# A change to a kernel

A Trainium2 kernel in raw Bass. Each change is traced through the code before it is run; then its result is given, and at the end why.

## The inputs

From the reference program:

~~~python
D_MODEL = 1024
BATCH = 1
SEQ = 512
DEPTH = 1
SSM_HEADS = 16
SSM_HEAD_DIM = 64
SSM_WIDTH = SSM_HEADS * SSM_HEAD_DIM
SSM_GROUPS = 2
SSM_STATE = 128
CONV_WIDTH = 4
CHUNK = 128
CONV_DIM = SSM_WIDTH + 2 * SSM_GROUPS * SSM_STATE
ATT_HEADS = 16
ATT_HEAD_DIM = 64
ATT_WIDTH = ATT_HEADS * ATT_HEAD_DIM
Q_BLOCK = 128
MIX_WIDTH = SSM_WIDTH + ATT_WIDTH
D_FF = 4 * D_MODEL
SPLITS = [SSM_WIDTH,
          SSM_WIDTH + CONV_DIM,
          SSM_WIDTH + CONV_DIM + SSM_HEADS,
          SSM_WIDTH + CONV_DIM + SSM_HEADS + ATT_WIDTH,
          SSM_WIDTH + CONV_DIM + SSM_HEADS + 2 * ATT_WIDTH,
          SSM_WIDTH + CONV_DIM + SSM_HEADS + 3 * ATT_WIDTH]
IN_COLS = SPLITS[-1] + ATT_HEADS
DEEPNORM_ALPHA = (2.0 * DEPTH) ** 0.25
DEEPNORM_BETA = (8.0 * DEPTH) ** -0.25
LN_EPS = 1e-5
RMS_EPS = 1e-5
CHUNK_2 = 64
N_PREV_CHUNKS = 8
BAND = N_PREV_CHUNKS + 1
D_MIX = D_MODEL
HEAD_DIM = 64
ATTN_WIDTH = D_MIX // 2
N_ATTN_HEADS = ATTN_WIDTH // HEAD_DIM
CONV_K = 3
def setup_inputs(seed=0):
    out = dict(first_inputs(seed))
    for name, value in second_inputs(seed + 1).items():
        if name != "x":
            out[name + "_2"] = value
    return out
def setup_inputs(seed=0):
    import zlib
    import numpy as np
    out = dict(_drawn_inputs(seed))
    spreads = {}
    factors = {'b_ada': 2.808,
     'conv_b': 8.0,
     'ssm_norm_w': 2.728,
     'ln1_b': 4.015,
     'ln2_b': 4.179,
     'q_norm_g_2': 8.0,
     'k_norm_g_2': 8.0,
     'rel_bias_2': 8.0}
    for name, (base, spread) in spreads.items():
        noise = np.random.default_rng([zlib.crc32(name.encode()), seed]).standard_normal(out[name].shape)
        drawn = base * np.exp(spread * noise) if base else spread * noise
        out[name] = __import__('jax').numpy.asarray(drawn.astype(out[name].dtype))
    for name, factor in factors.items():
        out[name] = (out[name] * factor).astype(out[name].dtype)
    return out
~~~

## The kernel

This version passes the check below. Parts that the changes do not touch are left out, as marked.

~~~python
from contextlib import ExitStack
import numpy as np
import concourse.bass as bass
from concourse import mybir
F32 = mybir.dt.float32
F32R = mybir.dt.float32r
ALU = mybir.AluOpType
ACT = mybir.ActivationFunctionType
AX = mybir.AxisListType.X
P = 128
S = 512
D = 1024
TB = S // P
KT = D // P
# ... lines 15 to 25 left out
FF = 4096
QUARTERS = FF // D
# ... lines 28 to 34 left out
U_XBC = 1
# ... lines 36 to 41 left out
U_WO2 = U_WO1 + 4
U_FF1 = U_WO2 + 4
QK_UNITS = tuple(range(U_QK, U_QK + 2)) + tuple(range(U_QK1, U_QK1 + 6))
U_QKV2 = U_FF1 + 8 * QUARTERS
U_CP = U_QKV2 + 6
U_WO3 = U_CP + 4
U_FF2 = U_WO3 + 4
UNITS = U_FF2 + 8 * QUARTERS
# ... lines 50 to 54 left out
N_FF1 = (6, 2)
N_QKV2 = (N_FF1[0] + 2 * QUARTERS, N_FF1[1] + 2 * QUARTERS)
N_WO3 = (N_QKV2[0] + 2, N_QKV2[1] + 1)
N_FF2 = (N_WO3[0] + 1, N_WO3[1] + 1)
P_WO2 = 1
P_FF1 = P_WO2 + 2
# ... lines 61 to 73 stand in the diff
XS_ORDER = (8, 9, 0, 2, 4, 6, 1, 3, 5, 7)
SSM_BANKS = (0, 1, 2, 3, 4, 5, 0, 1)
ADA_COL = 256
PT_BANKS = ((7, 2, 3), (1, 2, 3))
# ... lines 78 to 90 left out
        self.eng, self.sem, self.n, self.extra = eng, sem, 0, 0
# ... lines 92 to 95 left out
    def enter(self, i, per, first=0):
        self.start, self.per, self.extra = self.n, per, i * per - first * per
# ... lines 98 to 100 left out
def build(nc, x, c, w_ada, b_ada, w_in, conv_w, conv_b, dt_bias, a_log, d_skip, ssm_norm_w, f_bias,
# ... lines 102 to 104 left out
    with ExitStack() as ctx:
        def sb(name, shape, dt=F32):
            return ctx.enter_context(nc.sbuf_tensor(name, shape, dt))
        def sem(name):
            return ctx.enter_context(nc.semaphore(name))
        bank = [ctx.enter_context(nc.psum_tensor(f"bank{b}", [P, 512], F32)) for b in range(8)]
        raw = sb("raw", [P, 2, 2048])
        w_hi = sb("w_hi", [P, 2, 2048], F32R)
        w_lo = sb("w_lo", [P, 2, 2048], F32R)
# ... lines 114 to 116 left out
        a_hi, a_lo = [None] * 2, [None] * 2
        for n in (1, 0):
            a_hi[n], a_lo[n] = sb(f"a_hi{n}", [P, KT, S], F32R), sb(f"a_lo{n}", [P, KT, S], F32R)
        tmp = sb("tmp", [P, 2, S])
# ... lines 121 to 155 left out
        x1 = view(14336, TB, D)
        row = view(18432, 4, D)
        rl = view(0, 2, S)
        qkv2 = view(4096, 3, TB, 512)
# ... lines 160 to 168 left out
        ident = sb("ident", [P, P])
# ... lines 170 to 180 left out
        mod = sb("mod", [P, 80])
# ... lines 182 to 185 left out
        st = sb("st", [P, 16])
# ... lines 187 to 189 left out
        mv = sb("mv", [P, TB, 2])
        nhalf = sb("nhalf", [P, 64])
# ... lines 192 to 197 left out
        V_BADA, V_CONVW, V_CONVB, V_SSM = 0, 48, 96, 108
# ... lines 199 to 201 left out
        landed = [sem("landed0"), sem("landed1")]
        dt_hi_made, dt_made, x0_lo = sem("dt_hi_made"), sem("dt_made"), sem("x0_lo")
        w_hi_made, w_lo_made, ticks = sem("w_hi_made"), sem("w_lo_made"), sem("ticks")
        evac = [sem("evac0"), sem("evac1")]
        even_done = sem("even_done")
        turned = sem("turned")
        tile_made, a_hi_made, a_lo_made = sem("tile_made"), sem("a_hi_made"), sem("a_lo_made")
# ... lines 209 to 230 left out
        inv_made, inv_out, inv_in = sem("inv_made"), sem("inv_out"), sem("inv_in")
        band_hi, band_lo = sem("band_hi"), sem("band_lo")
        square_made, square_added, square_mm = sem("square_made"), sem("square_added"), sem("square_mm")
        s_mm, mx_made, p_made = sem("s_mm"), sem("mx_made"), sem("p_made")
# ... lines 235 to 241 stand in the diff
        rel_raw, ext_made = sem("rel_raw"), sem("ext_made")
        ext_out, rel_in, rel_made, pool_in = sem("ext_out"), sem("rel_in"), sem("rel_made"), sem("pool_in")
        rel_flip, bias_made = sem("rel_flip"), sem("bias_made")
        m_made, m_mm, out_sent = sem("m_made"), sem("m_mm"), sem("out_sent")
# ... lines 246 to 254 left out
        block = ctx.enter_context(nc.Block())
# ... lines 256 to 264 left out
        def pairs_loaded(u0):
            return sum(u <= u0 and u % 2 == u0 % 2 for u in QK_UNITS)
# ... lines 267 to 272 left out
        def own(half):
            return slice(HD * half, HD * half + HD)
        def other(half):
            return slice(HD - HD * half, P - HD * half)
        def by_query(features, side):
            return features.rearrange("p (q n) -> p q n", q=TB)[:, (slice(0, 4, 3), slice(1, 3))[side]]
# ... lines 279 to 284 stand in the diff
            return att[:, h // 2] if h < 16 else att2[:, h // 2 % 2]
        band_q, band_k = a_hi[1][:, 0:4].bitcast(F32), a_lo[1][:, 0:4].bitcast(F32)
        dt_hi = a_hi[1][:, 0].rearrange("p (k n) -> p k n", k=KT)
        dt_lo = a_lo[1][:, 0].rearrange("p (k n) -> p k n", k=KT)
        @block.sync
        def _(sp):
            def load(i, per, u0, src, k, split=True):
                if split and not (isinstance(i, int) and i * per + u0 < 3):
                    sp.wait_ge(w_lo_made, at(i, per, u0 - 1))
                sp.dma_start(raw[:, u0 % 2].rearrange("p (k n) -> p k n", k=k), src).then_inc(landed[u0 % 2], 16)
            def columns(i, per, u0, w, col, split=True):
                load(i, per, u0, w[:, :, bass.ds(col, 256)], 8, split)
# ... lines 297 to 337 left out
            def feed_forward(u0, w1, w2):
                with sp.Fori(0, QUARTERS) as i:
                    for b in range(4):
                        columns(i, 8, u0 + b, w1, at(i, D, 256 * b))
                    for b in range(4):
                        rows(i, 8, u0 + 4 + b, w2, at(i, 8, 4 * (b % 2)), 512 * (b // 2))
# ... lines 344 to 392 left out
        def _(pool):
            link = Link(pool, pool_link)
            def constants():
# ... lines 396 to 412 left out
                pool.memset(nhalf[:], -0.5).then_inc(consts, 1)
# ... lines 414 to 417 left out
            def inv_root(n, src, dst, scale, eps, signal, o=0):
                link(pool.tensor_scalar(st2[:, o:o + n], src, scale, eps, ALU.mult, ALU.add))
                pool.tensor_tensor(dst, st2[:, o:o + n], nhalf[:, 0:n], ALU.pow).then_inc(signal, 1)
            def head_root(n):
                pool.wait_ge(qk_sq, n + 1)
                part = head_rs[:, 32 * n:32 * n + 32]
                inv_root(32, part, part, 1.0 / HD, EPS2, qk_rs, 32 * n)
# ... lines 425 to 437 stand in the diff
            def save_rows():
                pool.wait_ge(scanned, 5)
                pool.dma_start(acs_d, dtf[0:16, 1, :]).then_inc(acs_out, 16)
                hi_part, rest = dtf[32:48, 3, :], dtf[32:48, 4, :]
                pool.wait_ge(w_lo_made, U_XBC + 5)
                pool.tensor_copy(hi_part.bitcast(F32R), dtf[32:48, 1, :]).then_inc(cum_hi, 1)
                pool.wait_ge(cum_hi, 1)
                pool.tensor_tensor(rest.bitcast(F32R), dtf[32:48, 1, :], hi_part, ALU.subtract).then_inc(cum_hi, 1)
                pool.wait_ge(cum_hi, 2)
                pool.dma_start(ncum_d[0], hi_part.bitcast(F32R)).then_inc(cum_out, 16)
                pool.dma_start(ncum_d[1], rest.bitcast(F32R)).then_inc(cum_out, 16)
# ... lines 449 to 490 left out
            def relative_mask():
                pool.wait_ge(rel_in, 32)
                pool.memset(relt[0:64, 0, :, 0:64], NEG).then_inc(rel_made, 1)
# ... lines 494 to 496 left out
            for part in range(4):
                if part % 2 == 0:
                    pool.wait_ge(w_hi_made, 1 + part // 2)
                cols = slice(512 * part, 512 * part + 512)
                ins = pool.tensor_tensor(w_lo[:, U_XBC % 2, cols], raw[:, U_XBC % 2, cols], w_hi[:, U_XBC % 2, cols].bitcast(F32), ALU.subtract)
# ... lines 502 to 516 left out
            def add_squares(pair):
                pool.wait_ge(square_made, pair + 1)
                if pair == 1:
                    ins = pool.tensor_tensor(square_sum, tmp[:, 0], tmp[:, 1], ALU.add)
                else:
                    pool.wait_ge(square_added, pair - 1)
                    ins = pool.tensor_tensor(square_sum, square_sum, tmp[:, pair % 2], ALU.add)
                ins.then_inc(square_added, 1)
# ... lines 525 to 537 left out
            lo(U_WO2)
            lo(U_WO2 + 1)
            rms_root(1, RMS_EPS)
            lo(U_WO2 + 2)
            load_row(1, ln1_g)
# ... lines 543 to 552 stand in the diff
                    for b in range(8):
                        lo(u0 + b + 2, i, 8)
# ... lines 555 to 573 stand in the diff
                pool.wait_ge(cp_read, 5 + n)
                link(pool.tensor_tensor(z, z, y, ALU.mult))
                link(pool.tensor_scalar(y, z, v1[:, V_CW2 + 4 + n:V_CW2 + 5 + n], None, ALU.mult))
                for lag in (1, 2):
                    w = v1[:, V_CW2 + 4 - 2 * lag + n:V_CW2 + 5 - 2 * lag + n]
                    link(pool.tensor_scalar(part[:, lag:], z[:, 0:S - lag], w, None, ALU.mult))
                    link(pool.tensor_tensor(y[:, lag:], y[:, lag:], part[:, lag:], ALU.add))
            def gate_conv(n):
                pool.wait_ge(cp_read, 7 + n)
                pool.wait_ge(a_lo_made, T_MIX + 2 + n)
                pool.tensor_tensor(tmp[:, 0], cp[:, 4 + n], cp[:, n], ALU.mult).then_inc(tile_made, 1)
            for u in range(U_CP, U_WO3):
# ... lines 586 to 595 left out
            pool.tensor_tensor(st[:, 12:16], st[:, 4:8], st[:, 4:8], ALU.mult).then_inc(r2_made, 1)
            feed_forward(U_FF2, 6)
        @block.scalar
        def _(act):
            link = Link(act, act_link)
            def hi(u0, i=0, per=0, late=0):
                act.wait_ge(landed[u0 % 2], at(i, 8 * per, 16 * (u0 // 2 + u0 % 2 + pairs_loaded(u0))))
                if not (isinstance(i, int) and i * per + u0 < 3):
                    act.wait_ge(ticks, at(i, 2 * per, 2 * u0 - 2 + late))
                act.activation(w_hi[:, u0 % 2], raw[:, u0 % 2], ACT.Copy).then_inc(w_hi_made, 1)
            def turned_hi(r0, buf, k, b, scale, bias=None):
                act.wait_ge(turned, r0 + k + 1)
                if bias is None:
                    act.activation(a_hi[buf][:, k], bank[b][:], ACT.Copy, scale=scale).then_inc(a_hi_made, 1)
# ... lines 610 to 616 stand in the diff
                    act.wait_ge(a_hi_made, t0 + k + 1)
                    if t0 + k >= 2:
                        act.wait_ge(a_lo_made, t0 + k - 1)
                    act.activation(tmp[:, k % 2], a_hi[buf][:, k].bitcast(F32), ACT.Identity, scale=-1.0, bias=bias(k)).then_inc(tile_made, 1)
                for k in range(KT):
                    turned_hi(r0, buf, k, k, scale(k), bias(k))
# ... lines 623 to 630 stand in the diff
                for t in range(TB):
                    act.wait_ge(after, n(t))
                    act.activation(junk, src[:, t], ACT.Square, accum_out=st[:, t:t + 1]).then_inc(y_sq, 1)
                    act.wait_ge(y_sq, 4 * turn + t + 1)
            def probabilities(h, src, dst):
                act.wait_ge(mx_made, h + 1)
                for q in range(TB):
                    n = (q + 1) * P
                    act.activation(dst[:, QO[q]:QO[q] + n], src(q), ACT.Exp, bias=mxs[:, h % 2, q:q + 1],
# ... lines 640 to 645 left out
            def fetch_inverse(h):
# ... lines 647 to 649 left out
                dst = inv_row if h < 16 else inv_row2
# ... lines 651 to 668 left out
            def feed_forward(u0, m0, n0, i, units):
                for b in range(2):
                    for j in range(4):
                        if j == 2:
                            hi(u0 + 2 * b + 2, i, 8)
                        elif b and j == 0:
                            hi(u0 + 3, i, 8)
                        k = 4 * b + j
                        act.wait_ge(ticks, at(i, 16, 2 * (u0 + 2 * b) + j + 1))
                        act.wait_ge(tile_made, at(i, 8, m0 + k - 1))
                        act.activation(rl[:, k % 2], bank[4 * b + j][:], ACT.Relu).then_inc(evac[b], 1)
                        act.wait_ge(evac[b], at(i, 8, 4 * n0[b] + j + 1))
                        act.activation(a_hi[1][:, k], rl[:, k % 2], ACT.Square).then_inc(a_hi_made, 1)
                for b in range(5, units):
                    hi(u0 + b, i, 8)
# ... lines 684 to 717 left out
            def copy_xs(m):
                b = XS_ORDER[m]
                act.wait_ge(xs_t, m + 1)
                dst = xs[:, b // 2, 512 * (b % 2):512 * (b % 2) + 512] if b < 8 else \
# ... lines 722 to 744 left out
            for n in range(CT):
                q = XBC_ORDER[n]
                act.wait_ge(ticks, 2 * U_XBC + n + 1)
                act.activation(xbc[:, q], bank[XBC_BANK[n % 4]][:], ACT.Identity, scale=v0[:, V_CONVW + 3 * CT + q:V_CONVW + 3 * CT + q + 1],
                               bias=v0[:, V_CONVB + q:V_CONVB + q + 1]).then_inc(tap_made, 1)
# ... lines 750 to 778 left out
            def split_hi(n, b):
# ... lines 780 to 783 left out
                for half in range(2):
                    first, second = (k_pair if n % 2 else q_pair)(pair, half)
# ... lines 786 to 811 left out
            def wo1_tile(n):
# ... lines 813 to 817 left out
                act.activation(yacc[:, t, 512 * half:512 * half + 512], bank[n % 2][:], ACT.Copy,
                               scale=st[:, 4 + t:5 + t]).then_inc(yacc_read, 1)
# ... lines 820 to 870 left out
            act.activation(st[:, 0:4], bank[2][:, 0:4], ACT.Copy).then_inc(y_sq, 4)
            act.wait_ge(ticks, 2 * U_WO1 + 7)
            hi(U_WO2)
            act.wait_ge(ticks, 2 * U_WO1 + 8)
            for n in (6, 7):
                wo1_tile(n)
            hi(U_WO2 + 1)
# ... lines 878 to 903 stand in the diff
            act.wait_ge(rel_flip, 1)
            for n in range(2):
                for half in range(2):
                    act.activation(relt[:, 1 - n, 4 * half:4 * half + 4].rearrange("p s k -> p (s k)"), bank[REL_BANKS[n][half]][:], ACT.Copy)\
                        .then_inc(bias_made, 1)
            hi(U_CP + 2)
            for n, band in enumerate((band_q, band_k)):
# ... lines 911 to 913 left out
            def mix_hi(j):
                act.wait_ge(tile_made, M_MIX + j + 1)
                act.activation(a_hi[1][:, MIX_K[j]], tmp[:, 0], ACT.Copy).then_inc(a_hi_made, 1)
            def band_high(pair):
                act.wait_ge(o_made, 16 + 2 * pair + 2)
                act.activation(a_hi[1][:, pair], att2[:, pair % 2], ACT.Copy).then_inc(band_hi, 1)
# ... lines 920 to 950 left out
            feed_forward(U_FF2, M_HID2, N_FF2, QUARTERS - 1, 8)
        @block.vector
        def _(dve):
            link = Link(dve, dve_link)
            def tile_lo(t0, m0, buf, k, i=0, per=0):
                dve.wait_ge(a_hi_made, at(i, per, t0 + 1))
                dve.tensor_tensor(a_lo[buf][:, k], tmp[:, m0 % 2], a_hi[buf][:, k].bitcast(F32), ALU.subtract)\
                    .then_inc(a_lo_made, 1)
            def tmp_free(t0, i=0, per=0):
                if not (isinstance(i, int) and i * per + t0 < 2):
                    dve.wait_ge(a_lo_made, at(i, per, t0 - 1))
            def split_affine(m0, buf, scale):
# ... lines 963 to 968 stand in the diff
                    dve.scalar_tensor_tensor(a_lo[buf][:, k0 + k], bank[banks[k]][:], scale(k), a_hi[buf][:, k0 + k].bitcast(F32),
                                             ALU.mult, ALU.subtract).then_inc(a_lo_made, 1)
            def maxima(h, src):
                if h:
                    dve.wait_ge(mx_made, h)
                for q in range(TB):
                    ins = dve.reduce_max(rinv[:, 0, q:q + 1], src(q), AX)
                link(ins)
# ... lines 977 to 990 left out
            def att_low(pair):
                dve.wait_ge(a_hi_made, T_ATT + pair + 1)
                dve.scalar_tensor_tensor(a_lo[0][:, pair], att[:, pair], v1[:, V_ATT + pair:V_ATT + pair + 1],
                                         a_hi[0][:, pair].bitcast(F32), ALU.mult, ALU.subtract).then_inc(a_lo_made, 1)
            def band_low(pair):
                dve.wait_ge(band_hi, pair + 1)
                dve.tensor_tensor(a_lo[1][:, pair], att2[:, pair % 2], a_hi[1][:, pair].bitcast(F32), ALU.subtract).then_inc(band_lo, 1)
            def half_stats(t, half):
                ins = dve.bn_stats(stat[:, 2 * t + half], x1[:, t, 512 * half:512 * half + 512])
                if half:
                    link(ins)
                    link(dve.bn_aggr(mv[:, t], stat[:, 2 * t:2 * t + 2].rearrange("p a b -> p (a b)")))
                    dve.tensor_scalar(mv[:, t, 1:2], mv[:, t, 1:2], LN_EPS, None, ALU.add).then_inc(ln_var, 1)
# ... lines 1004 to 1017 stand in the diff
                    dve.tensor_tensor(x1[:, t], x1[:, t], row[:, 2], ALU.add).then_inc(ln_made, 1)
            def wait_row(u0, p0, t, i=0, u_per=0, p_per=0):
                if t % 2 == 0:
                    dve.wait_ge(even_done, at(i, 2 * p_per, 2 * p0 + t // 2 + 1))
                else:
                    dve.wait_ge(ticks, at(i, 2 * u_per, 2 * u0 + 3 + t // 2))
            def feed_forward(u0, t0, m0, n0, p0, i, add):
                for b in range(2):
                    for j in range(4):
                        k = 4 * b + j
                        dve.wait_ge(evac[b], at(i, 8, 4 * n0[b] + j + 1))
                        tmp_free(t0 + k, i, 8)
                        dve.tensor_tensor(tmp[:, k % 2], rl[:, k % 2], rl[:, k % 2], ALU.mult).then_inc(tile_made, 1)
                        dve.wait_ge(tile_made, at(i, 8, m0 + k + 1))
                        tile_lo(t0 + k, m0 + k, 1, k, i, 8)
                for b in range(2):
                    for t in range(TB):
                        wait_row(u0 + 4 + 2 * b, p0 + b, t, i, 8, 2)
                        dve.wait_ge(evac[b], at(i, 8, 4 * (n0[b] + 1) + t))
                        add(b, t, slice(512 * b, 512 * b + 512))
            def weigh(acc, src, before, signal, middle=None, between=None):
# ... lines 1039 to 1041 left out
                for k in range(1, KT):
# ... lines 1043 to 1046 left out
                    ins = dve.scalar_tensor_tensor(acc, src(k), cact[:, k:k + 1], acc, ALU.mult, ALU.add)
# ... lines 1048 to 1054 left out
            def start():
# ... lines 1056 to 1067 left out
                for half in range(2):
                    cols = slice(1024 * half, 1024 * half + 1024)
# ... lines 1070 to 1079 left out
            def softplus(part):
# ... lines 1081 to 1099 left out
                else:
# ... lines 1101 to 1106 left out
                    for ch in range(TB):
                        cols = slice(ch * P, ch * P + P)
# ... lines 1109 to 1112 left out
            def convolve(n):
                q = XBC_ORDER[n]
                dve.wait_ge(tap_made, n + 1)
                for lag in (1, 2, 3):
                    w = V_CONVW + (3 - lag) * CT + q
                    ins = dve.scalar_tensor_tensor(xbc[:, q, lag:], bank[XBC_BANK[n % 4]][:, 0:S - lag], v0[:, w:w + 1],
# ... lines 1119 to 1137 left out
            def ssd():
# ... lines 1139 to 1160 left out
                for ch in range(TB):
# ... lines 1162 to 1169 left out
                    if ch:
                        for g in range(2):
                            part = slice(512 * g, 512 * g + 512)
                            d = e[:, 0, 8 * g:8 * g + 8].unsqueeze(2).broadcast_to([P, 8, HD])
                            ins = dve.tensor_tensor(by_head(off[:, part]), by_head(bank[2 + g][:]), d, ALU.mult)
                        link(ins)
                        link(dve.tensor_tensor(yc, off, yc, ALU.add))
                    for g in range(2):
                        part = slice(512 * g, 512 * g + 512)
                        dve.tensor_tensor(yc[:, part], bank[g][:], yc[:, part], ALU.add).then_inc(y_made, 1)
                    if ch < TB - 1:
                        if ch:
                            link(dve.tensor_tensor(by_head(prev), by_head(prev), per_head(e[:, 1]), ALU.mult))
                        for g in range(2):
                            part = slice(512 * g, 512 * g + 512)
# ... lines 1185 to 1224 left out
            def window_sums(n):
                src, at_ = cp[:, 6 + n], 0
                for lag in (1, 2) if n == 0 else (1, 2, 4, 8):
                    dst = cp[:, at_]
# ... lines 1229 to 1231 left out
            def pooling(n):
                u = cp[:, 6 + n]
                for po, place, w in ((0, 0, 2 if n == 0 else 8), (64, 1, 4 if n == 0 else 16)):
# ... lines 1235 to 1237 left out
                    ins = dve.scalar_tensor_tensor(u[h, 16:], cp[h, place, 16:], 1.0 / w, u[h, 16:], ALU.mult, ALU.subtract)
# ... lines 1239 to 1304 left out
            for t in range(TB):
                ins = dve.tensor_tensor(yacc[:, t], yacc[:, t], row[:, 0], ALU.mult)
            link(ins)
            dve.wait_ge(xre_in, 16)
            for t in range(TB):
                link(dve.scalar_tensor_tensor(yacc[:, t], xre[:, t], ALPHA, yacc[:, t], ALU.mult, ALU.add))
            dve.wait_ge(rs_made, 2)
            dve.wait_ge(g_made, 2)
            for half in range(2):
                for t in range(TB):
                    part = slice(512 * half, 512 * half + 512)
# ... lines 1316 to 1345 stand in the diff
            dve.wait_ge(ln_made, 4)
            for b in range(2):
                dve.wait_ge(evac[b], 4 * (N_FF1[b] + 2 * (QUARTERS - 1)))
            for t in range(TB):
# ... lines 1350 to 1357 stand in the diff
            def read_cp(n):
                dve.wait_ge(rrow_made, 1)
                dve.wait_ge(ticks, 2 * U_CP + n + 1)
                dve.tensor_tensor(cp[:, CP_ORDER[n]], bank[CP_BANKS[n % 2]][:], tmp[:, 1], ALU.mult).then_inc(cp_read, 1)
# ... lines 1362 to 1415 left out
            for half in range(2):
                for t in range(TB):
                    part = x1[:, t, 512 * half:512 * half + 512]
# ... lines 1419 to 1428 left out
        def _(pe):
            def three(out_, hi_a, lo_a, hi_b, lo_b, start, stop):
                pe.matmul(out_, hi_a, hi_b, start=start, stop=False)
                pe.matmul(out_, hi_a, lo_b, start=False, stop=False)
                return pe.matmul(out_, lo_a, hi_b, start=False, stop=stop)
# ... lines 1434 to 1463 left out
            def row_half(u0, b, s, act_buf, kk0, first, final, wait=None, i=0, per=0, ready=None):
# ... lines 1465 to 1467 left out
                for m, (k, t) in enumerate(order):
                    kk = kk0 + k
                    if wait and t == 0:
                        pe.wait_ge(a_lo_made, wait(kk))
                    if ready is not None and t == 0:
                        pe.wait_ge(ready, kk + 1)
                    a = slice(P * t, P * t + P)
                    w = slice(512 * k, 512 * k + 512)
                    last = three(bank[4 * s + t][:], a_hi[act_buf][:, kk, a], a_lo[act_buf][:, kk, a],
                                 w_hi[:, slot, w], w_lo[:, slot, w], first and k == 0, final and k == 3)
                    if m % 8 == 7:
                        last.then_inc(ticks, 1)
                    elif b == 1 and m % 8 == 3:
                        last.then_inc(even_done, 1)
            def row_pair(u0, s, n_use, act_buf, t0=None, i=0, per=0, uses=0, tstep=0):
                if n_use:
                    pe.wait_ge(evac[s], at(i, 4 * uses, 4 * n_use))
# ... lines 1485 to 1509 stand in the diff
                for n in (2 * d, 2 * d + 1):
                    if b == 0:
                        if d:
# ... lines 1513 to 1515 left out
                    for k in range(4):
                        a, w, kk = slice(P * (n % 4), P * (n % 4) + P), slice(512 * k, 512 * k + 512), 4 * b + k
                        last = three(bank[n % 2][:], a_hi[1][:, kk, a], a_lo[1][:, kk, a],
                                     w_hi[:, u % 2, w], w_lo[:, u % 2, w], kk == 0, kk == KT - 1)
                last.then_inc(ticks, 1)
# ... lines 1521 to 1527 left out
            def turn(src, n=KT, first=0, banks=range(KT)):
# ... lines 1529 to 1613 left out
            def products():
                pe.wait_ge(conv_act, 4)
                for b in range(2):
                    for k in range(4):
                        t, g = 2 * b + k // 2, k % 2
                        part = slice(P * t, P * t + P)
# ... lines 1620 to 1767 left out
            wo1_half(3, 1)
            pe.wait_ge(g_made, 4)
            pe.wait_ge(o_made, 16)
            pe.wait_ge(y_sq, 8)
# ... lines 1772 to 1788 stand in the diff
            for t in range(TB):
                last = pe.matmul(bank[4][:, P * t:P * t + P], st[:, 4 + t:5 + t].broadcast_to([P, P]), ident[:], start=True, stop=True)
            last.then_inc(rrow_mm, 1)
            pe.wait_ge(evac[0], 4 * N_WO3[0])
            def cp_tile(n):
                column_tile(U_CP + n // 2, n % 2, 0, bank[CP_BANKS[n % 2]][:])
            def cp_part(n, k0, k1):
                if k0 == 0:
                    if n % 2 == 0:
                        pe.wait_ge(w_lo_made, U_CP + n // 2 + 1)
                    if n in (4, 5):
                        pe.wait_ge(tile_made, M_MIX + n - 3)
# ... lines 1801 to 1804 left out
                if k1 == KT:
                    last.then_inc(ticks, 1)
# ... lines 1807 to 1879 left out
            pe.wait_ge(evac[1], 4 * N_FF2[1])
            turn(x1, 4, 0, N3_BANKS)
            row_half(U_WO3 + 2, 1, 0, 1, 0, False, True)
            pe.wait_ge(a_lo_made, T_N3 + 4)
            for t in range(TB):
                pe.wait_ge(evac[0], 4 * N_WO3[0] + t + 1)
                for k in range(4, KT):
# ... lines 1887 to 1893 stand in the diff
        "w_mlp1_2", "w_mlp2_2"]
def kernel(**inputs):
    import numpy as _np
    import concourse.bacc as _bacc
# ... lines 1898 to 1909 left out
~~~

## The check

Each version is built for the chip and then run in the instruction-level simulator with its race detector on. The run must end, and the outputs must be finite and agree with the reference within bounds. A version can fail by a data race, a semaphore race, a deadlock, NaN or inf, wrong values, a read of memory that it has not written, or a refusal by the build. The simulator fills memory that was never written with NaN and refuses most reads of bytes that still belong to an earlier tile. The race detector takes semaphore waits and drains, with what follows from them, as order. Queue order serves between TensorE's matmuls and transposes, except in the row-tile case below; on another engine it does not order a compute instruction's write after an earlier compute instruction's read, whatever the distance. It also counts as data races, when nothing orders them, two engines on one PSUM bank and 32-partition quadrant, reads included; two matmuls from different row tiles of one tiling mode into one bank and quadrant; and two Pool instructions in which different Q7 cores both read or both write the same 16 partitions, the cores being counted from each operand's start partition. A wait on an engine's compute instruction covers its earlier compute instructions. Most reads of SBUF or PSUM bytes last written under another tensor's name are refused, padding included.

## Change 1, to the kernel above

~~~diff
--- before.py
+++ after.py
@@ -61,13 +61,14 @@
 P_WO3 = P_FF1 + 2 * QUARTERS + 3
 P_FF2 = P_WO3 + 2
 T_H, T_SSM, T_ATT, T_X1 = 0, 8, 16, 24
-T_HID1 = 32
+T_HID1 = T_X1 + 16
 T_N2 = T_HID1 + 32
-T_MIX = T_N2 + 8
+T_MIX = T_N2 + 16
 T_N3 = T_MIX + 4
 T_HID2 = T_N3 + 8
-M_H, M_X1, M_HID1, M_N2, M_MIX, M_HID2 = 0, 8, 16, 48, 56, 60
-R_H, R_SSM, R_X1, R_N2, R_N3 = 0, 8, 16, 24, 32
+M_H, M_X1, M_HID1, M_N2, M_MIX, M_HID2 = 0, 8, 24, 56, 72, 76
+R_H, R_SSM, R_X1, R_N2, R_N3 = 0, 8, 16, 32, 48
+LN_ITEMS = [(pair, 4 * half + k) for half in range(2) for pair in range(2) for k in range(4)]
 XS_BANKS = (4, 5)
 XBC_BANK = (1, 2, 3, 0)
 XBC_ORDER = (8, 9, 10, 11, 0, 1, 2, 3, 4, 5, 6, 7)
@@ -235,7 +236,7 @@
         pt_t, pt_made, o_mm, o_made = sem("pt_t"), sem("pt_made"), sem("o_mm"), sem("o_made")
         rows_in, g_mm, g_made, xre_in, acc0 = sem("rows_in"), sem("g_mm"), sem("g_made"), sem("xre_in"), sem("acc0")
         cp_read, rrow_mm, rrow_made, r2_made, xhat_made = sem("cp_read"), sem("rrow_mm"), sem("rrow_made"), sem("r2_made"), sem("xhat_made")
-        ln_shift, xhat_last = sem("ln_shift"), sem("xhat_last")
+        ln_shift, xhat_last, lo_part = sem("ln_shift"), sem("xhat_last"), sem("lo_part")
         ln_var, ln_rs, ln_made, sum_made = sem("ln_var"), sem("ln_rs"), sem("ln_made"), sem("sum_made")
         band_in = [sem("band_in0"), sem("band_in1")]
         qk_sq, qk_rs, qk_made, q2_t, q2_made = sem("qk_sq"), sem("qk_rs"), sem("qk_made"), sem("q2_t"), sem("q2_made")
@@ -279,6 +280,12 @@
         def inverse_rows(h, side):
             rows_ = (inv_row if h < 16 else inv_row2)[own(h % 2)]
             return rows_.rearrange("p (n q) -> p q n", q=TB)[:, (slice(0, 4, 3), slice(1, 3))[side]]
+        def tokens(pair):
+            return slice(256 * pair, 256 * pair + 256)
+        def turned_item(pair, k):
+            return bank[4 + 2 * pair + k % 2][:, 256 * (k % 4 // 2):256 * (k % 4 // 2) + 256]
+        def rest_item(j):
+            return tmp[:, j // 2 % 2, 256 * (j % 2):256 * (j % 2) + 256]
         def value_out(side):
             return bank[3][own(side), 256:512].rearrange("p (q n) -> p q n", q=2)
         def att_pair(h):
@@ -425,13 +432,27 @@
             def rms_root(turn, eps):
                 pool.wait_ge(y_sq, 4 * turn + 4)
                 inv_root(4, st[:, 0:4], st[:, 4:8], 1.0 / D, eps, rs_made)
-            def ln_root(turn):
-                for t in range(TB):
-                    pool.wait_ge(ln_var, 4 * turn + t + 1)
-                    pool.tensor_tensor(st[:, 8 + t:9 + t], mv[:, t, 1:2], nhalf[:, 0:1], ALU.pow).then_inc(ln_rs, 1)
-            def lo(u0, i=0, per=0):
+            def ln_root(turn, t):
+                pool.wait_ge(ln_var, 4 * turn + t + 1)
+                pool.tensor_tensor(st[:, 8 + t:9 + t], mv[:, t, 1:2], nhalf[:, 0:1], ALU.pow).then_inc(ln_rs, 1)
+            def both_parts(u0):
+                pool.wait_ge(landed[u0 % 2], 16 * (u0 // 2 + u0 % 2 + pairs_loaded(u0)))
+                pool.wait_ge(ticks, 2 * u0 - 2)
+                for part in range(4):
+                    cols = slice(512 * part, 512 * part + 512)
+                    ins = pool.tensor_copy(w_hi[:, u0 % 2, cols], raw[:, u0 % 2, cols])
+                    if part == 3:
+                        ins.then_inc(w_hi_made, 1)
+                        pool.wait_ge(w_hi_made, u0 + 1)
+                    else:
+                        link(ins)
+                    ins = pool.tensor_tensor(w_lo[:, u0 % 2, cols], raw[:, u0 % 2, cols], w_hi[:, u0 % 2, cols].bitcast(F32), ALU.subtract)
+                    ins.then_inc(lo_part if part < 3 else w_lo_made, 1)
+            def lo(u0, i=0, per=0, turn=None):
                 pool.wait_ge(w_hi_made, at(i, per, u0 + 1))
                 for part in range(4):
+                    if part == 3 and turn is not None:
+                        ln_root(turn, 0)
                     cols = slice(512 * part, 512 * part + 512)
                     last = pool.tensor_tensor(w_lo[:, u0 % 2, cols], raw[:, u0 % 2, cols], w_hi[:, u0 % 2, cols].bitcast(F32), ALU.subtract)
                 last.then_inc(w_lo_made, 1)
@@ -543,10 +564,10 @@
             load_row(2, ln1_b)
             pool_weights()
             lo(U_WO2 + 3)
-            lo(U_WO2 + 4)
-            ln_root(0)
-            pool.wait_ge(xhat_last, 2)
-            lo(U_FF1 + 1)
+            lo(U_WO2 + 4, turn=0)
+            for t in range(1, TB):
+                ln_root(0, t)
+            both_parts(U_FF1 + 1)
             pool.memset(yacc, 0.0).then_inc(acc0, 1)
             def feed_forward(u0, n_last):
                 with pool.Fori(0, QUARTERS - 1) as i:
@@ -555,19 +576,20 @@
                 for b in range(n_last):
                     lo(u0 + 8 * (QUARTERS - 1) + b + 2)
             relative_tiles()
-            feed_forward(U_FF1, 7)
-            ln_root(1)
-            pool.wait_ge(xhat_last, 4)
-            relative_mask()
-            lo(U_QKV2 + 1)
+            feed_forward(U_FF1, 6)
+            lo(U_QKV2, turn=1)
+            for t in range(1, TB):
+                ln_root(1, t)
             load_row(1, ln2_g)
             load_row(2, ln2_b)
+            both_parts(U_QKV2 + 1)
+            relative_mask()
             lo(U_QKV2 + 2)
             rms_root(2, EPS2)
             lo(U_QKV2 + 3)
+            lo(U_QKV2 + 4)
             head_root(0)
-            for u in range(U_QKV2 + 4, U_CP):
-                lo(u)
+            lo(U_QKV2 + 5)
             head_root(1)
             def short_conv(n):
                 z, y, part = cp[:, 2 + n], cp[:, 4 + n], view(1536, S)
@@ -610,7 +632,7 @@
                 else:
                     act.activation(a_hi[buf][:, k], bank[b][:], ACT.Identity, scale=scale, bias=bias).then_inc(a_hi_made, 1)
             def normalize(turn, t):
-                act.wait_ge(ln_shift, 3 * turn + t + 1)
+                act.wait_ge(ln_shift, 2 * turn + t + 1)
                 act.activation(x1[:, t], x1[:, t], ACT.Identity, scale=st[:, 8 + t:9 + t], bias=st2[:, 4 + t:5 + t]).then_inc(xhat_made, 1)
             def turned_affine(r0, t0, buf, scale, bias):
                 def rest(k):
@@ -623,8 +645,21 @@
                     if k:
                         rest(k - 1)
                 rest(KT - 1)
-            def read_rows(u0, s, dst, scale=None):
-                for t in range(TB):
+            def affine_items(r0, t0, scale, bias, js):
+                def rest(j):
+                    pair, k = LN_ITEMS[j]
+                    act.wait_ge(a_hi_made, t0 + j + 1)
+                    act.wait_ge(a_lo_made, t0 + max(j - 3, 0))
+                    act.activation(rest_item(j), a_hi[0][:, k, tokens(pair)].bitcast(F32), ACT.Identity, scale=-1.0, bias=bias(k)).then_inc(tile_made, 1)
+                for j in js:
+                    pair, k = LN_ITEMS[j]
+                    act.wait_ge(turned, r0 + j // 4 * 4 + 3 + j % 2)
+                    if j % 4 >= 2:
+                        act.wait_ge(a_lo_made, t0 + j - 1)
+                    act.activation(a_hi[0][:, k, tokens(pair)], turned_item(pair, k), ACT.Identity, scale=scale(k), bias=bias(k)).then_inc(a_hi_made, 1)
+                    rest(j)
+            def read_rows(u0, s, dst, scale=None, ts=range(TB)):
+                for t in ts:
                     act.wait_ge(ticks, 2 * u0 + 3 + t // 2)
                     act.activation(dst(t), bank[4 * s + t][:], ACT.Copy, scale=scale(t) if scale else 1.0).then_inc(evac[s], 1)
             def squares(turn, src, junk, after, n):
@@ -878,26 +913,29 @@
             hi(U_WO2 + 2)
             hi(U_WO2 + 3)
             hi(U_WO2 + 4)
-            for t in range(TB - 1):
+            for t in range(2):
                 normalize(0, t)
-            hi(U_FF1 + 1)
-            turned_affine(R_X1, T_X1, 0, lambda k: mod[:, 48 + k:49 + k], lambda k: mod[:, 56 + k:57 + k])
+            affine_items(R_X1, T_X1, lambda k: mod[:, 48 + k:49 + k], lambda k: mod[:, 56 + k:57 + k], range(16))
             with act.Fori(0, QUARTERS - 1) as i:
                 feed_forward(U_FF1, M_HID1, N_FF1, i, 10)
             feed_forward(U_FF1, M_HID1, N_FF1, QUARTERS - 1, 9)
-            for t in range(TB - 1):
+            for t in range(2):
                 normalize(1, t)
-            hi(U_QKV2 + 1)
-            turned_affine(R_N2, T_N2, 0, lambda k: mod[:, 64 + k:65 + k], lambda k: mod[:, 72 + k:73 + k])
+            for js in (range(12), range(12, 16)):
+                affine_items(R_N2, T_N2, lambda k: mod[:, 64 + k:65 + k], lambda k: mod[:, 72 + k:73 + k], js)
+                if js[0] == 0:
+                    hi(U_QKV2 + 2)
             junk = view(10240, D)
-            hi(U_QKV2 + 2)
             squares(2, x1, junk, ln_made, lambda t: 4 + t + 1)
+            hi(U_QKV2 + 3)
             act.wait_ge(rs_made, 3)
             for n in range(3):
                 if n:
-                    hi(U_QKV2 + 2 * n + 1)
                     hi(U_QKV2 + 2 * n + 2)
-                read_rows(U_QKV2 + 2 * n, n % 2, lambda t: qkv2[:, n, t], lambda t: st[:, 4 + t:5 + t])
+                for pair in range(2):
+                    if n == 1 and pair:
+                        hi(U_QKV2 + 5)
+                    read_rows(U_QKV2 + 2 * n, n % 2, lambda t: qkv2[:, n, t], lambda t: st[:, 4 + t:5 + t], (2 * pair, 2 * pair + 1))
             act.wait_ge(rrow_mm, 1)
             act.activation(tmp[:, 1], bank[4][:], ACT.Copy).then_inc(rrow_made, 1)
             hi(U_CP + 1)
@@ -963,6 +1001,10 @@
                 for k in range(KT):
                     dve.wait_ge(tile_made, m0 + k + 1)
                     dve.scalar_tensor_tensor(a_lo[buf][:, k], bank[k][:], scale(k), tmp[:, k % 2], ALU.mult, ALU.add).then_inc(a_lo_made, 1)
+            def split_item(j, m0, scale):
+                pair, k = LN_ITEMS[j]
+                dve.wait_ge(tile_made, m0 + j + 1)
+                dve.scalar_tensor_tensor(a_lo[0][:, k, tokens(pair)], turned_item(pair, k), scale(k), rest_item(j), ALU.mult, ALU.add).then_inc(a_lo_made, 1)
             def split_turned(t0, buf, scale, banks, k0=0):
                 for k in range(len(banks)):
                     dve.wait_ge(a_hi_made, t0 + k + 1)
@@ -1004,14 +1046,24 @@
             def shift(turn, t):
                 dve.wait_ge(ln_rs, 4 * turn + t + 1)
                 dve.scalar_tensor_tensor(st2[:, 4 + t:5 + t], mv[:, t, 0:1], -1.0, st[:, 8 + t:9 + t], ALU.mult, ALU.mult).then_inc(ln_shift, 1)
-            def normalize_last(turn):
-                t = TB - 1
-                dve.wait_ge(ln_rs, 4 * turn + TB)
-                for half in range(2):
-                    part = x1[:, t, 512 * half:512 * half + 512]
-                    dve.tensor_scalar(part, part, mv[:, t, 0:1], st[:, 8 + t:9 + t], ALU.subtract, ALU.mult).then_inc(xhat_last, 1)
+            def normalize_half(turn, t, half):
+                dve.wait_ge(ln_rs, 4 * turn + t + 1)
+                part = x1[:, t, 512 * half:512 * half + 512]
+                dve.tensor_scalar(part, part, mv[:, t, 0:1], st[:, 8 + t:9 + t], ALU.subtract, ALU.mult).then_inc(xhat_last, 1)
+            def last_tokens(turn, m0, scale):
+                split_item(0, m0, scale)
+                half_stats(TB - 1, 1)
+                split_item(1, m0, scale)
+                normalize_half(turn, 2, 0)
+                normalize_half(turn, 3, 0)
+                split_item(2, m0, scale)
+                split_item(3, m0, scale)
+                normalize_half(turn, 2, 1)
+                normalize_half(turn, 3, 1)
+                for j in range(4, 16):
+                    split_item(j, m0, scale)
             def gain(turn):
-                dve.wait_ge(turned, (R_X1, R_N2)[turn] + 8)
+                dve.wait_ge(turned, (R_X1, R_N2)[turn] + 16)
                 dve.wait_ge(rows_in, 32 * turn + 32)
                 for t in range(TB):
                     link(dve.tensor_tensor(x1[:, t], x1[:, t], row[:, 1], ALU.mult))
@@ -1316,30 +1368,31 @@
                     wait_row(U_WO2 + 2 * half, P_WO2 + half, t)
                     dve.scalar_tensor_tensor(x1[:, t, part], bank[4 * half + t][:], st[:, 4 + t:5 + t], row[:, 0, part],
                                              ALU.mult, ALU.mult).then_inc(evac[half], 1)
-                    if half and t >= 2:
-                        shift(0, 2 * t - 4)
+                    if half and t == 2:
+                        shift(0, 1)
                     dve.wait_ge(evac[half], 4 * N_WO2[half] + t + 1)
                     dve.tensor_tensor(x1[:, t, part], x1[:, t, part], yacc[:, t, part], ALU.add).then_inc(sum_made, 1)
-                    if half and t == 2:
-                        shift(0, 1)
+                    if half and t == 1:
+                        shift(0, 0)
                     dve.wait_ge(sum_made, 4 * half + t + 1)
-                    half_stats(t, half)
-            normalize_last(0)
-            split_affine(M_X1, 0, lambda k: mod[:, 48 + k:49 + k])
+                    if not half or t < TB - 1:
+                        half_stats(t, half)
+            last_tokens(0, M_X1, lambda k: mod[:, 48 + k:49 + k])
             gain(0)
             dve.wait_ge(acc0, 1)
             def accumulate(b, t, part):
                 dve.tensor_tensor(yacc[:, t, part], bank[4 * b + t][:], yacc[:, t, part], ALU.add).then_inc(evac[b], 1)
             def accumulate_last(b, t, part):
                 dve.tensor_tensor(x1[:, t, part], bank[4 * b + t][:], row[:, 3, part], ALU.mult).then_inc(evac[b], 1)
-                if b and t >= 2:
-                    shift(1, 2 * t - 4)
+                if b and t == 2:
+                    shift(1, 1)
                 dve.wait_ge(evac[b], 4 * (N_FF1[b] + 2 * QUARTERS - 1) + t + 1)
                 dve.tensor_tensor(x1[:, t, part], x1[:, t, part], yacc[:, t, part], ALU.add).then_inc(sum_made, 1)
-                if b and t == 2:
-                    shift(1, 1)
+                if b and t == 1:
+                    shift(1, 0)
                 dve.wait_ge(sum_made, 8 + 4 * b + t + 1)
-                half_stats(t, b)
+                if not b or t < TB - 1:
+                    half_stats(t, b)
             with dve.Fori(0, QUARTERS - 1) as i:
                 feed_forward(U_FF1, T_HID1, M_HID1, N_FF1, P_FF1, i, accumulate)
             dve.wait_ge(g_made, 4)
@@ -1350,8 +1403,7 @@
                 link(dve.tensor_tensor(yacc[:, t], yacc[:, t], row[:, 3], ALU.mult))
                 link(dve.scalar_tensor_tensor(yacc[:, t], x1[:, t], ALPHA, yacc[:, t], ALU.mult, ALU.add))
             feed_forward(U_FF1, T_HID1, M_HID1, N_FF1, P_FF1, QUARTERS - 1, accumulate_last)
-            normalize_last(1)
-            split_affine(M_N2, 0, lambda k: mod[:, 64 + k:65 + k])
+            last_tokens(1, M_N2, lambda k: mod[:, 64 + k:65 + k])
             gain(1)
             pool_counts()
             head_norm()
@@ -1485,25 +1537,76 @@
                 for b in range(2):
                     wait = None if t0 is None else lambda kk: at(i, tstep, t0 + kk + 1)
                     row_half(u0, b, s, act_buf, 4 * b, b == 0, b == 1, wait, i, per)
-            def turn_blocks(turn, n0):
-                def block(t, half):
+            def turn_pair(turn, pair, half):
+                for t in (2 * pair, 2 * pair + 1):
+                    if half == 0:
+                        if pair == 0:
+                            pe.wait_ge(xhat_made, 2 * turn + t + 1)
+                        else:
+                            pe.wait_ge(xhat_last, 4 * turn + t - 1)
+                    elif pair:
+                        pe.wait_ge(xhat_last, 4 * turn + t + 1)
                     for k in range(4 * half, 4 * half + 4):
-                        last = pe.transpose(bank[k][:, P * t:P * t + P], x1[:, t, P * k:P * k + P], ident[:])
-                        if t == TB - 1:
+                        last = pe.transpose(turned_item(pair, k)[:, P * (t % 2):P * (t % 2) + P], x1[:, t, P * k:P * k + P], ident[:])
+                        if t % 2:
                             last.then_inc(turned, 1)
+            def turn_behind(turn, t0, n0, j):
+                if j == 1:
+                    pe.wait_ge(evac[1], 4 * n0[1])
+                    turn_pair(turn, 1, 0)
+                elif j == 3:
+                    pe.wait_ge(a_lo_made, t0 + 4)
+                    turn_pair(turn, 0, 1)
+                elif j == 7:
+                    turn_pair(turn, 1, 1)
+            def first_turned(turn, n0):
+                pe.wait_ge(evac[1], 4 * n0[1] - 2)
+                turn_pair(turn, 0, 0)
                 pe.wait_ge(evac[0], 4 * n0[0])
-                for t in range(2):
-                    pe.wait_ge(xhat_made, 3 * turn + t + 1)
-                    block(t, 0)
-                pe.wait_ge(evac[1], 4 * n0[1])
-                for t in range(2):
-                    block(t, 1)
-                pe.wait_ge(xhat_made, 3 * turn + 3)
-                block(2, 0)
-                block(2, 1)
+            def wait_part(u0, turn, part):
+                if part < 3:
+                    pe.wait_ge(lo_part, 3 * turn + part + 1)
+                else:
+                    pe.wait_ge(w_lo_made, u0 + 1)
+            def first_columns():
+                first_turned(0, N_FF1)
                 for half in range(2):
-                    pe.wait_ge(xhat_last, 2 * turn + half + 1)
-                    block(TB - 1, half)
+                    for n0 in (0, 2):
+                        u = U_FF1 + n0 // 2
+                        if half == 0 and n0 == 0:
+                            pe.wait_ge(w_lo_made, u + 1)
+                        for j in range(8 * half, 8 * half + 8):
+                            pair, k = LN_ITEMS[j]
+                            if n0 == 0:
+                                pe.wait_ge(a_lo_made, T_X1 + j + 1)
+                            elif pair == 0 and k % 2 == 0:
+                                wait_part(u, 0, k // 2)
+                            for n in (n0, n0 + 1):
+                                w = slice(256 * k + P * (n % 2), 256 * k + P * (n % 2) + P)
+                                last = three(bank[n][:, tokens(pair)], w_hi[:, u % 2, w], w_lo[:, u % 2, w],
+                                             a_hi[0][:, k, tokens(pair)], a_lo[0][:, k, tokens(pair)], j == 0, j == 15)
+                                if j == 15:
+                                    last.then_inc(ticks, 1)
+                            if n0 == 0:
+                                turn_behind(0, T_X1, N_FF1, j)
+            def first_rows():
+                first_turned(1, N_QKV2)
+                for j, (pair, k) in enumerate(LN_ITEMS):
+                    u = U_QKV2 + k // 4
+                    if j == 0:
+                        pe.wait_ge(w_lo_made, u + 1)
+                    elif k >= 4 and pair == 0:
+                        wait_part(u, 1, k - 4)
+                    pe.wait_ge(a_lo_made, T_N2 + j + 1)
+                    for t in (2 * pair, 2 * pair + 1):
+                        a, w = slice(P * t, P * t + P), slice(512 * (k % 4), 512 * (k % 4) + 512)
+                        last = three(bank[t][:], a_hi[0][:, k, a], a_lo[0][:, k, a], w_hi[:, u % 2, w], w_lo[:, u % 2, w],
+                                     k == 0, k == KT - 1)
+                        if k % 4 == 3 and t % 2:
+                            last.then_inc(ticks, 1)
+                        elif k == 7:
+                            last.then_inc(even_done, 1)
+                    turn_behind(1, T_N2, N_QKV2, j)
             def wo1_half(d, b):
                 u = U_WO1 + 2 * (d // 2) + b
                 pe.wait_ge(w_lo_made, u + 1)
@@ -1772,17 +1875,18 @@
             pe.wait_ge(yacc_read, 8)
             row_pair(U_WO2, 0, N_WO2[0], 0, T_ATT)
             row_pair(U_WO2 + 2, 1, N_WO2[1], 0)
-            turn_blocks(0, N_FF1)
-            def feed_forward(u0, t_act, t0, n0):
-                with pe.Fori(0, QUARTERS) as i:
-                    for b in range(2):
+            def feed_forward(u0, t_act, t0, n0, i, first=False):
+                for b in range(2):
+                    if first and b == 0:
+                        first_columns()
+                    else:
                         column_pair(u0 + 2 * b, b, n0[b], 0, t_act if b == 0 else None, i=i, per=8, uses=2)
-                    for b in range(2):
-                        row_pair(u0 + 4 + 2 * b, b, n0[b] + 1, 1, t0 if b == 0 else None, i=i, per=8, uses=2, tstep=8)
-            feed_forward(U_FF1, T_X1, T_HID1, N_FF1)
-            turn_blocks(1, N_QKV2)
-            pe.wait_ge(a_lo_made, T_N2 + 4)
-            row_pair(U_QKV2, 0, N_QKV2[0], 0, T_N2)
+                for b in range(2):
+                    row_pair(u0 + 4 + 2 * b, b, n0[b] + 1, 1, t0 if b == 0 else None, i=i, per=8, uses=2, tstep=8)
+            feed_forward(U_FF1, None, T_HID1, N_FF1, 0, True)
+            with pe.Fori(1, QUARTERS) as i:
+                feed_forward(U_FF1, None, T_HID1, N_FF1, i)
+            first_rows()
             row_pair(U_QKV2 + 2, 1, N_QKV2[1], 0)
             row_pair(U_QKV2 + 4, 0, N_QKV2[0] + 1, 0)
             pe.wait_ge(evac[1], 4 * N_WO3[1])
@@ -1887,7 +1991,8 @@
                     last = pe.transpose(bank[N3_BANKS[k]][:, P * t:P * t + P], x1[:, t, P * k:P * k + P], ident[:])
                     if t == TB - 1:
                         last.then_inc(turned, 1)
-            feed_forward(U_FF2, T_N3, T_HID2, N_FF2)
+            with pe.Fori(0, QUARTERS) as i:
+                feed_forward(U_FF2, T_N3, T_HID2, N_FF2, i)
 _INS = ["x", "c", "w_ada", "b_ada", "w_in", "conv_w", "conv_b", "dt_bias", "a_log", "d_skip", "ssm_norm_w", "f_bias",
         "attn_norm_w", "w_out", "ln1_g", "ln1_b", "w_ff_in", "w_ff_out", "ln2_g", "ln2_b", "norm1_g_2", "w_in_2",
         "q_norm_g_2", "k_norm_g_2", "rel_bias_2", "conv_w_2", "pool_w_2", "pool_scale_2", "w_out_2", "norm2_g_2",
~~~

### Trace

1. Diff hunks in order.
- Constants: LN now has 16 items per turn. T_X1=24, T_HID1=40; M_X1=8, M_HID1=24; R_X1=16, R_N2=32, R_N3=48. `LN_ITEMS` runs half, pair, k.
- New semaphore `lo_part`.
- `tokens`, `turned_item` (banks 4 to 7), `rest_item` (quarters of `tmp`).
- Pool: per-token `ln_root`; `both_parts` writes `w_hi` and `w_lo`, increments `w_hi_made`, `lo_part`, `w_lo_made`; `lo` gains `turn`.
- Pool sequence: `both_parts(U_FF1 + 1)` and `both_parts(U_QKV2 + 1)` replace `lo`; `feed_forward` last count 7 becomes 6.
- Scalar: `normalize` stride 2; `affine_items`; `read_rows` with `ts`; two `hi` calls (U_FF1+1, U_QKV2+1) removed, others moved.
- Vector: `split_item`, `normalize_half`, `last_tokens`; shifts moved; `gain` waits for 16.
- Tensor: `turn_pair`, `turn_behind`, `first_turned`, `wait_part`, `first_columns`, `first_rows`; the first quarter is peeled off the loop.

2. Constants. T_N2=40+32=72, T_MIX=72+16=88. M_N2=24+32=56, M_MIX=56+16=72, M_HID2=76. R_N2=16+16, R_N3=32+16. Each matches 16 increments per LN turn.

3. Can the LN chain deadlock at the start of turn 0? `shift(0, 0)` follows vector t=1, after `half_stats(0, 1)`; it needs `ln_rs` 1, made before part 3 of `lo(U_WO2 + 4, turn=0)`. That needs only `w_hi_made` U_FF1+1, from scalar `hi(U_WO2 + 4)`, issued before `normalize`. `shift(0, 1)` follows the stats of t=1. The last token's stats sit after `split_item(0)`, which needs only tokens 0 and 1. `normalize_half(2,0)` waits for `ln_rs` 3 and `normalize_half(3,0)` for 4; Pool loops t=1..3 before `both_parts`. No cycle.

4. Do the transposes match their counts? `turn_pair` order is (0,0), (1,0) behind j=1, (0,1) behind j=3, (1,1) behind j=7, four `turned` each: the order of `LN_ITEMS`. The scalar wait is `r0 + j // 4 * 4 + 3 + j % 2`: j=0 gives 3 and j=1 gives 4, so both k of a shared bank (k and k+2) are in. j=15 gives 16. `xhat_last` is 1,2 for half 0 of tokens 2,3 and 3,4 for half 1, matching `4 * turn + t - 1` and `+ t + 1`.

5. PSUM conflicts in banks 4 to 7. Item 2 shares bank 4 with item 0; scalar waits for `a_lo_made` t0+1 before item 2, so the vector read of item 0 is over. Item 3 waits for t0+2. Items 4 and 5 use banks 6 and 7 while vector is on 4 and 5. Half 1 refills banks 4 and 5 after `a_lo_made` t0+4, and 6 and 7 after the j=7 wait for t0+8. Ordered. The Trainium skill makes same bank and quadrant reads a collision, and these waits separate them.

6. `tmp` quarters: `rest_item(j)` reuses j-4's bytes; `t0 + max(j - 3, 0)` requires the low part of j-4. At j=4 this is t0+1. Closed.

7. Accumulation in `first_columns`: banks 0 to 3 get `start` only at j==0, on columns 0:256. Columns 256:512 first arrive at j=4 without it. By the Trainium skill, `first_mm` clears the whole bank's bits, so clear columns are overwritten. Pair 0's later k add. `first_rows` gives each bank t its own k==0 start. Values hold.

8. Ticks of `first_rows`: k=3 for pairs 0 and 1, then k=7 for pairs 0 and 1: four; `even_done` takes two. `read_rows` needs 2u+3 for t=0,1: pair 0 at k=7. Correct.

9. Around U_FF1+1 and U_QKV2+1, `w_hi_made` now has two incrementing engines. Before, only scalar `hi` made it for these units. Now Pool runs, for U_FF1+1, `ins.then_inc(w_hi_made, 1)` at part 3, then `pool.wait_ge(w_hi_made, u0 + 1)`, value U_FF1+2. Could scalar's next `hi`, for U_FF1+2, supply that increment first?
- Before it, `w_hi_made` is U_FF1+1, ordered by `lo(U_WO2 + 4)`.
- `hi(U_FF1 + 2)` is called at b=0, j=2. It waits for its load and for `ticks` 2*(U_FF1+2)-2 = 2*U_FF1+2.
- Its load waits for `w_lo_made` U_FF1+1, the low part of U_FF1, not of U_FF1+1.

10. When do ticks reach 2*U_FF1+2? `first_columns` loops half, then n0. The order is: half 0 of n0=0; half 0 of n0=2; half 1 of n0=0; half 1 of n0=2. The n0=2 half-0 pass calls `wait_part` with k=0 and k=2, so parts 0 and 1: `lo_part` 2. Then half 1 of n0=0 reaches j==15 and both columns tick, giving 2*U_FF1+2. Parts 2 and 3 are demanded only by half 1 of n0=2, afterwards. Thus the tick releasing scalar needs Pool only through part 1.

11. Does something else hold scalar back? At j=0 and j=1 the `tile_made` waits are 23 and 24; M_X1+16=24, all made by scalar itself in `affine_items`. The `evac[0]` waits are on its own Relu increments. Vector does wait for `acc0`, which Pool gives after `both_parts`, but scalar reaches `hi` at j=2 before needing vector's first `tile_made` of the quarter (j=2 needs 25). PE's waits in half 1 of n0=0 are on `a_lo_made`, from `last_tokens`, which precedes vector's `acc0` wait. No edge leads from Pool's part 3 to scalar's increment.

12. So the two increments are unordered: Pool's copy of part 3 and scalar's Copy of U_FF1+2. Either can carry `w_hi_made` from U_FF1+1 to U_FF1+2, the value Pool awaits. If scalar's comes first, Pool's subtract of part 3 may read `w_hi` before its own copy has landed: Pool program order alone is no completion order there. The wait no longer identifies its increment.

13. Second place, `both_parts(U_QKV2 + 1)`. Scalar runs items 0 to 11, then `hi(U_QKV2 + 2)`, waiting for `ticks` 2*U_QKV2+2. `first_rows` gives the second tick at j=7 (pair 1, k=3), whereas `wait_part` first acts at j=8 (k=4). Scalar is therefore released with no part of U_QKV2+1 required. Its load needs only `w_lo_made` U_QKV2+1, from `lo(U_QKV2, turn=1)`. The same ambiguity arises, wider.

14. `lo_part` itself: Pool alone increments it, parts 0 to 2 per turn, waited as 3*turn+part+1; part 3 uses `w_lo_made`. Sound. `lo` counts: the last quarter's b=0..5 covers units +2 to +7, then U_QKV2, then `both_parts`. No unit is lost.

15. The LN chain, banks and accumulation close. The remaining fault is `w_hi_made` incremented by Pool and scalar without order, first at U_FF1+1 and again at U_QKV2+1. A stale read of part 3 would be its consequence on some schedules; the unordered increments stand on every schedule. The forecast is a semaphore race on `w_hi_made`. The doubt is whether Pool is far enough ahead that the detector sees nothing.

Verdict before the run: it fails with a semaphore race (chance of passing: 22 in 100).

### Result

The version failed with a semaphore race.

~~~text
SemaphoreRace: Activation (I-1911) increments semaphore 105:w_hi_made from 33 to 34 and is not ordered after Pool (I-674)'s wait for it >= 33, which can be met by Pool (I-672) (incremented it to 33) and also by this update: on hardware the wait may pass after either.
~~~

## Trying a fix

Steps 9 to 12 found this. Pool (I-672) raises w_hi_made to 33 for U_FF1 + 1 and Pool (I-674) waits for it; Activation (I-1911) is the 33 to 34 Copy of U_FF1 + 2. Step 13's twin at U_QKV2 + 1 is mended alike.

~~~diff
--- before.py
+++ after.py
@@ -917,4 +917,5 @@
                 normalize(0, t)
             affine_items(R_X1, T_X1, lambda k: mod[:, 48 + k:49 + k], lambda k: mod[:, 56 + k:57 + k], range(16))
+            act.wait_ge(w_hi_made, U_FF1 + 2)
             with act.Fori(0, QUARTERS - 1) as i:
                 feed_forward(U_FF1, M_HID1, N_FF1, i, 10)
@@ -925,4 +926,5 @@
                 affine_items(R_N2, T_N2, lambda k: mod[:, 64 + k:65 + k], lambda k: mod[:, 72 + k:73 + k], js)
                 if js[0] == 0:
+                    act.wait_ge(w_hi_made, U_QKV2 + 2)
                     hi(U_QKV2 + 2)
             junk = view(10240, D)
~~~

Each new wait puts the scalar increment after Pool's, which Pool's own wait counts, so that wait cannot be met by the wrong one. Both waits stand before the next scalar increment, so only Pool can supply the last count. Pool's copies need earlier ticks, a landed load and, before them, the variance chain, which the scalar items already issued feed; no cycle shows. The risk is another fault hidden by this one, or a left-out wait in load_row. Chance of passing: 78 in 100.

The patched version passed the check.

The run confirms that the two added waits clear the check; no run tested either alone, and the patched version was not run on a chip. The patch cures the fault with real order: scalar's next increment now follows Pool's. The first wait stands before the loop, so it also holds back the Relus at `j` 0 and 1, an overlap that a wait just before `hi(U_FF1 + 2)` would keep.

## Why change 1 failed

Rule: for a wait for at least a count, where each increment adds one, an increment that the wait did not count must be ordered after the wait or after the increments that it counted; the message states the case. Before the change scalar alone made these counts, in its own order, and Pool's `lo` only waited for them.

On a chip a late Pool could pass the wait with its part 3 copy unfinished. Whether the subtract then reads stale bytes is not settled: the Trainium skill's page "GPSIMD Engine Reference" warns of reads of partitions that a different core wrote, and here each core reads its own.

The trace in hindsight. The forecast was right. Steps 9 to 12 decided it, and the message confirms their pair of increments. Recounted against the code, the constants of step 2 and the counts of steps 4 and 8 hold. Step 12's "Pool program order alone is no completion order there" holds for the race detector; whether a chip reads stale bytes there is unsettled rather than refuted: the Trainium skill's warning covers partitions that a different core wrote. Step 15's stale read rests on the same sentence. Step 3's "needs only" leaves out the wait for `ln_var` 1 in `ln_root(0, 0)`; `half_stats(0, 1)` gives that count before `shift(0, 0)`, so the step's conclusion stands. Step 13's second site is not named by the message; the patched version adds a scalar wait there too, and no run shows that site failing. Step 15's doubt, whether Pool runs too far ahead for detection, is settled: the detector objects to the missing order itself.

To carry over. When a second engine starts to increment a counting semaphore, check for each wait on it that the other engine's next increment is ordered after that wait or after the increments that the wait counts. Trace which part of the work the releasing tick really required.
